# Two-layer encoder with three gated attention branches and squared-ReLU MLP

A Trainium2 kernel in Tile, and a series of changes to it. Each change is traced through the code, then its result is given.

For each of two layers the kernel projects 512 tokens into three attention branches (4 `a`, 4 `c` and 8 `b` heads), gates and sums them, then applies output projection, layer norm and an MLP. Matrix operands are split into `hi` and `lo` float32r parts, and `mm3` adds three products in a PSUM bank. The attention loop walks 64 slots (head, query block): `scores` runs two slots ahead, `turn` and `gather` transpose the probabilities through `tx` and `ptl` tiles, and `settle` and `values` follow one to two heads later. Between slots, `work` pumps the remaining projections and gates as generators paced by `rate`, while `chores` prepares keys and queries. `Stream` loads weight blocks in planned order into two raw slots and four split slots per pool; tracked tile dependencies and slot counts order the engines.

## The inputs

The reference program's inputs, by name, type and shape:

~~~text
x: float32 [1, 512, 1024]
w_in: float32 [2, 1024, 5376]
b_gate: float32 [2, 3072]
q_norm_b: float32 [2, 64]
k_norm_b: float32 [2, 64]
rpb_c: float32 [2, 4, 15, 31]
w_branch_a: float32 [2, 256, 1024]
w_branch_b: float32 [2, 512, 1024]
w_branch_c: float32 [2, 256, 1024]
w_out: float32 [2, 1024, 1024]
ln1_g: float32 [2, 1024]
ln1_b: float32 [2, 1024]
w_up: float32 [2, 1024, 4096]
w_down: float32 [2, 4096, 1024]
ln2_g: float32 [2, 1024]
ln2_b: float32 [2, 1024]
~~~

## The kernel

This version passes the check below.

~~~python
from collections import deque
from contextlib import ExitStack, nullcontext
import numpy as np
import concourse.bass as bass
import concourse.tile as tile
from concourse import mybir
from concourse._compat import with_exitstack
from concourse.masks import make_identity
F32 = mybir.dt.float32
F32R = mybir.dt.float32r
AF = mybir.ActivationFunctionType
ALU = mybir.AluOpType
AX = mybir.AxisListType
P = 128
L = 2
S = 512
D = 1024
FF = 4096
KB = D // P
TB = S // P
HD = 64
GRID_W = 64
ROWS = S // GRID_W
CC = 16
RAWS = 2
AHEAD = 4
FIRST = [1, 1, 0, 0, 0, 0]
SQ = 32
NEG = -1e30
ALPHA = (2 * L) ** 0.25
LN_EPS = 1e-5
RMS_EPS = 1e-6
SCALE = HD ** -0.5
A_CONFIGS = ((128, 1), (512, 4), (2048, 16))
C_KEYS = {0: (0, 2), 1: (0, 3), 2: (1, 4), 3: (2, 4)}
C_OFF = {0: 0, 1: 256, 2: 640, 3: 1024}
C_WID = 1280
LINE = 16
class Split:
    def __init__(self, hi, lo):
        self.hi, self.lo = hi, lo
    def __getitem__(self, i):
        return Split(self.hi[i], self.lo[i])
    def map(self, f):
        return Split(f(self.hi), f(self.lo))
class Work:
    def __init__(self):
        self.queue = deque()
        self.owed = 0.0
    def add(self, *generators):
        self.queue.extend(generators)
    def step(self):
        try:
            return next(self.queue[0])
        except StopIteration:
            self.queue.popleft()
            return 0
    def pump(self, cost):
        self.owed += cost
        while self.queue and self.owed > 0:
            c = self.step()
            if c is None:
                break
            self.owed -= c
        self.owed = min(self.owed, 0.0)
    def finish(self, generator):
        while generator in self.queue:
            if self.step() is None:
                raise RuntimeError("blocked")
    def flush(self):
        while self.queue:
            if self.step() is None:
                raise RuntimeError("blocked")
class Chores:
    def __init__(self):
        self.queue = []
        self.turn = 0
    def add(self, generator):
        self.queue.append([generator, 0])
    def step(self, waits):
        for c in self.queue:
            if waits and c[1] > self.turn:
                continue
            try:
                n = next(c[0])
            except StopIteration:
                self.queue.remove(c)
                return True
            if n is not None:
                c[1] = self.turn + n
                return True
        return False
    def pump(self):
        self.turn += 1
        self.step(True)
        if len(self.queue) > 2:
            self.step(True)
    def flush(self):
        while self.queue:
            if not self.step(False):
                raise RuntimeError("blocked")
@with_exitstack
def encoder(ctx: ExitStack, tc: tile.TileContext, x, x_t, w_qkv, w_c, w_gate, b_gate, qn, kn, rpb,
            w_ba, w_bb, w_bc, w_out, ln1_g, ln1_b, w_up, w_down, ln2_g, ln2_b,
            mask_a, rope_a, rope_b, out):
    nc = tc.nc
    const = ctx.enter_context(tc.tile_pool(name="const", bufs=1))
    wts = ctx.enter_context(tc.tile_pool(name="wts", bufs=1))
    glob = ctx.enter_context(tc.tile_pool(name="glob", bufs=1))
    dram = ctx.enter_context(tc.tile_pool(name="dram", bufs=1, space=bass.MemoryType.DRAM))
    edge = ctx.enter_context(tc.tile_pool(name="edge", bufs=1, side="right"))
    edge.tile([P, LINE // 2], F32, name="edge")
    psum = ctx.enter_context(tc.tile_pool(name="psum", bufs=8, space=bass.MemoryType.PSUM))
    def bank(name):
        return psum.tile([P, 512], F32, tag="ps", name=name)
    def f32(ap):
        return ap.bitcast(F32)
    ident = const.tile([P, P], F32, name="ident")
    make_identity(nc, ident)
    nhalf = const.tile([P, 16], F32, name="nhalf")
    nc.vector.memset(nhalf, -0.5)
    def mm3(ps, lhs, rhs, start, stop):
        nc.tensor.matmul(ps, lhs.hi, rhs.hi, start=start, stop=False)
        nc.tensor.matmul(ps, lhs.hi, rhs.lo, start=False, stop=False)
        nc.tensor.matmul(ps, lhs.lo, rhs.hi, start=False, stop=stop)
    extra = [None]
    def cuts(i):
        return [slice(0, 512), slice(512, 1024)] if i < 2 else [slice(None)]
    class Stream:
        def __init__(self):
            self.todo, self.issued, self.ready = deque(), deque(), deque()
            self.used = [0, 0]
            self.turn, self.burst = 0, 1
            self.split_count = self.issue_count = 0
        def plan(self, srcs, more=None):
            more = more or [0] * len(srcs)
            self.todo.extend(zip(srcs, more))
        def split(self):
            raw, more, _ = self.issued.popleft()
            pool = extra[0] if more else wts
            self.used[more] += 1
            hi = pool.tile([P, 1024], F32R, tag="whi", name="whi", bufs=AHEAD)
            lo = pool.tile([P, 1024], F32R, tag="wlo", name="wlo", bufs=AHEAD)
            for s in cuts(self.split_count):
                nc.scalar.activation(hi[:, s], raw[:, s], AF.Copy)
                nc.vector.tensor_tensor(lo[:, s], raw[:, s], f32(hi[:, s]), op=ALU.subtract)
            self.split_count += 1
            w = Split(hi, lo)
            w.more = more
            self.ready.append(w)
        def issue(self):
            while self.todo and len(self.issued) < RAWS:
                src, more = self.todo.popleft()
                raw = wts.tile([P, 1024], F32, tag="raw", name="raw", bufs=RAWS)
                for s in cuts(self.issue_count):
                    nc.sync.dma_start(raw[:, s], src[:, s])
                self.issue_count += 1
                self.issued.append((raw, more, self.turn))
        def advance(self):
            self.turn += 1
            n = self.burst
            while n and self.issued and self.issued[0][2] < self.turn:
                more = self.issued[0][1]
                if self.used[more] == AHEAD:
                    break
                self.split()
                n -= 1
            self.issue()
        def take(self, k):
            if not self.ready:
                self.issue()
                self.split()
            w = self.ready.popleft()
            self.advance()
            v = w.map(lambda t: t.rearrange("p (k n) -> p k n", k=k))
            v.more = w.more
            return v
        def free(self, w):
            self.used[w.more] -= 1
    stream = Stream()
    def split_psum(dst, ps, scale=None):
        if scale is None:
            nc.scalar.activation(dst.hi, ps, AF.Copy)
            nc.vector.tensor_tensor(dst.lo, ps, f32(dst.hi), op=ALU.subtract)
        else:
            nc.scalar.activation(dst.hi, ps, AF.Copy, scale=scale)
            nc.vector.scalar_tensor_tensor(dst.lo, ps, scale, f32(dst.hi), op0=ALU.mult, op1=ALU.subtract)
    xT = Split(glob.tile([P, TB, KB, P], F32R, name="xTh"), glob.tile([P, TB, KB, P], F32R, name="xTl"))
    def transpose_in(tb, row):
        for g in range(2):
            ps = bank("pst")
            for j in range(4):
                k = 4 * g + j
                nc.tensor.transpose(ps[:, j * P:(j + 1) * P], row[:, k * P:(k + 1) * P], ident)
            split_psum(xT[:, tb, 4 * g:4 * g + 4], ps.rearrange("p (a b) -> p a b", a=4))
    def load_x(pool, src):
        xs = []
        for tb in range(TB):
            t = pool.tile([P, D], F32, tag=f"x{tb}", name="x")
            nc.sync.dma_start(t, src[tb * P:(tb + 1) * P, :])
            xs.append(t)
        return xs
    def add_stats(pool, z, ps, n, scale, st):
        s = slice(n * 512, (n + 1) * 512)
        nc.vector.scalar_tensor_tensor(z[:, s], z[:, s], scale, ps, op0=ALU.mult, op1=ALU.add)
        if st is not None:
            nc.vector.bn_stats(st[:, n], z[:, s])
    def layer_norm(pool, z, st, gb, after=None):
        mv = pool.tile([P, LINE], F32, tag="mv", name="mv", bufs=4)[:, :2]
        nc.vector.bn_aggr(mv, st.rearrange("p a b -> p (a b)"))
        ve = pool.tile([P, LINE], F32, tag="ve", name="ve", bufs=4)[:, :2]
        nc.vector.tensor_scalar(ve[:, :1], mv[:, 1:2], LN_EPS, None, op0=ALU.add)
        nc.gpsimd.tensor_tensor(ve[:, 1:], ve[:, :1], nhalf[:, :1], op=ALU.pow)
        nc.vector.scalar_tensor_tensor(z, z, mv[:, 0:1], gb[:, 0], op0=ALU.subtract, op1=ALU.mult)
        for s in (slice(0, 512), slice(512, 1024)):
            nc.vector.scalar_tensor_tensor(z[:, s], z[:, s], ve[:, 1:], gb[:, 1, s], op0=ALU.mult, op1=ALU.add)
            if after:
                after(s)
    def stats_tile(pool):
        return pool.tile([P, LINE], F32, tag="st", name="st", bufs=4)[:, :12].rearrange("p (a b) -> p a b", a=2)
    def load_gb(pool, g, b):
        t = pool.tile([P, 2, D], F32, tag="gb", name="gb", bufs=1)
        for i, v in enumerate((g, b)):
            nc.sync.dma_start(t[:, i], bass.AP(tensor=v.tensor, offset=v.offset, ap=[[0, P], [1, D]]))
        return t
    ropea = const.tile([P, 2, TB, 16], F32, name="ropea")
    ropeb = const.tile([P, 2, TB, HD], F32, name="ropeb")
    def by_columns(t):
        return t.rearrange("p (r q c) -> p q r c", r=ROWS, q=TB, c=CC)
    def blocks(t):
        return t.rearrange("p (q r c) -> p q r c", r=ROWS, q=TB, c=CC)
    def as_is(t):
        return t
    def attention(l, keep, qk, open_heads):
        work = Work()
        V, raws = {}, {}
        flags = set()
        chores = Chores()
        def value_tile():
            return pool.tile([P, TB, 2, 2 * HD], F32R, tag="v", name="v", bufs=3)
        def put_value(v, ps):
            split_psum(Split(v[..., :HD], v[..., HD:]), ps)
        def raw_tile(name, n):
            raws[name] = qk.tile([P, TB, n], F32, tag="rw", name="rw", bufs=1)
        def project(n, evac, cost, before=None, order=None):
            per = 1024 // n
            nw = KB // per
            w, ps = [], {}
            order = order or [(tb, i) for tb in range(TB) for i in range(nw)]
            for tb, i in order:
                if before:
                    before(tb, i)
                while len(w) <= i:
                    w.append(stream.take(per))
                if i == 0:
                    ps[tb] = bank("psq")[:, :n]
                for j in range(per):
                    k = i * per + j
                    mm3(ps[tb], xT[:, tb, k], w[i][:, j], k == 0, k == KB - 1)
                    yield cost
                if tb == TB - 1:
                    stream.free(w[i])
                if i == nw - 1:
                    evac(tb, ps[tb])
        def a_qk(tb, ps):
            if tb == 0:
                raw_tile("a", 512)
            nc.scalar.activation(raws["a"][:, tb], ps, AF.Copy)
            v = raws["a"][:, tb].rearrange("p (h d) -> p h d", d=HD)
            x1 = v[:, :, 0:16]
            t1 = qk.tile([P, 8, 16], F32, tag="ra1", name="ra1", bufs=1)
            t2 = qk.tile([P, 8, 16], F32, tag="ra2", name="ra2", bufs=1)
            cos = ropea[:, 0, tb][:, None, :].to_broadcast([P, 8, 16])
            s0 = ropea[:, 1, tb, 0:8][:, None, :].to_broadcast([P, 8, 8])
            s1 = ropea[:, 1, tb, 8:16][:, None, :].to_broadcast([P, 8, 8])
            nc.vector.tensor_tensor(t1, x1, cos, op=ALU.mult)
            nc.vector.tensor_tensor(t2[:, :, 0:8], v[:, :, 8:16], s0, op=ALU.mult)
            nc.vector.tensor_tensor(t2[:, :, 8:16], v[:, :, 0:8], s1, op=ALU.mult)
            nc.vector.tensor_tensor(x1, t1, t2, op=ALU.add)
        def a_v(tb, ps):
            if tb == 0:
                V["a"] = [value_tile(), value_tile()]
            for i in range(2):
                put_value(V["a"][i][:, tb], ps[:, i * P:(i + 1) * P].rearrange("p (h d) -> p h d", d=HD))
        def b_kv(tb, ps):
            if tb == 0:
                assert "a1" in flags
                raw_tile("b", 640)
                V["b"] = value_tile()
            nc.scalar.activation(raws["b"][:, tb, 512:], ps[:, :P], AF.Copy)
            put_value(V["b"][:, tb], ps[:, P:].rearrange("p (h d) -> p h d", d=HD))
        def b_q(tb, ps):
            nc.scalar.activation(raws["b"][:, tb, :512], ps, AF.Copy)
            chores.add(norm_rotate(tb))
        def norm_rotate(tb):
            raw = raws["b"][:, tb]
            r = raw.rearrange("p (h d) -> p h d", d=HD)
            sq = pool.tile([P, 10, HD], F32, tag="sq", name="sq", bufs=2)
            nc.scalar.activation(sq, r, AF.Square)
            cs = pool.tile([P, 2, 2, HD], F32, tag="cs", name="cs", bufs=1)
            nc.vector.tensor_tensor(cs, gqk, ropeb[:, :, tb][:, None].to_broadcast([P, 2, 2, HD]), op=ALU.mult)
            yield 1
            ss = pool.tile([P, 2, LINE], F32, tag="ss", name="ss", bufs=2)[:, :, :10]
            nc.vector.tensor_reduce(ss[:, 0], sq, axis=AX.X, op=ALU.add)
            nc.vector.tensor_scalar(ss[:, 0], ss[:, 0], 1.0 / HD, RMS_EPS, op0=ALU.mult, op1=ALU.add)
            nc.gpsimd.tensor_tensor(ss[:, 1], ss[:, 0], nhalf[:, :10], op=ALU.pow)
            yield 2
            nc.vector.tensor_tensor(r, r, ss[:, 1][:, :, None].to_broadcast([P, 10, HD]), op=ALU.mult)
            t2 = pool.tile([P, 10, HD], F32, tag="sq", name="t2", bufs=2)
            spans = ((0, 8), (8, 10))
            for i, (h0, h1) in enumerate(spans):
                r4, t4 = (t[:, h0:h1].rearrange("p h (a b d) -> p h a b d", a=2, b=2) for t in (r, t2))
                sin = cs[:, i, 1].rearrange("p (a b d) -> p a b d", a=2, b=2)
                for b in range(2):
                    nc.gpsimd.tensor_tensor(t4[:, :, :, b], r4[:, :, :, 1 - b],
                                            sin[:, None, :, b].to_broadcast([P, h1 - h0, 2, 16]), op=ALU.mult)
            yield 2
            for i, (h0, h1) in enumerate(spans):
                nc.vector.tensor_tensor(r[:, h0:h1], r[:, h0:h1],
                                        cs[:, i, 0][:, None, :].to_broadcast([P, h1 - h0, HD]), op=ALU.mult)
            nc.vector.tensor_tensor(r, r, t2, op=ALU.add)
            if tb == TB - 1:
                flags.add("b")
        def wide(out, name):
            w = stream.take(KB)
            ps = bank(name)
            out.append(ps)
            for k in range(KB):
                mm3(ps, w[:, k], xT[:, :, k], k == 0, k == KB - 1)
                yield 1
            stream.free(w)
        c_rows = {}
        def c_project(m):
            got = []
            yield from wide(got, "psc")
            c_rows[m] = keep.tile([P, S], F32, tag="t", name="ct", bufs=2)
            nc.scalar.activation(blocks(c_rows[m]), by_columns(got[0]), AF.Copy)
        def c_values(m):
            while m == 0 and "a" not in flags or m == 1 and ("a", 1) not in oT:
                yield None
            V["c", m] = value_tile()
            ps = bank("psv")
            for tb in range(TB):
                nc.tensor.transpose(ps[:, tb * P:(tb + 1) * P], c_rows[m][:, tb * P:(tb + 1) * P], ident)
            put_value(V["c", m], ps.rearrange("p (t h d) -> p t h d", t=TB, d=HD))
            yield 0.5
        pairs = {}
        def transposed(raw, col):
            ps = bank("psk")
            for tb in range(TB):
                nc.tensor.transpose(ps[:, tb * P:(tb + 1) * P], raw[:, tb, col:col + P], ident)
            return ps
        def head_k(ps, h, src=as_is, dst=as_is):
            k = Split(pool.tile([P, S], F32R, tag="kh", name="kh", bufs=3),
                      pool.tile([P, S], F32R, tag="kl", name="kl", bufs=3))
            own = slice(h * HD, (h + 1) * HD)
            for i in (h, 1 - h):
                to = slice(i * HD, (i + 1) * HD)
                nc.scalar.activation(dst(k.hi[to]), src(ps[own]), AF.Copy)
                nc.vector.tensor_tensor(dst(k.lo[to]), src(ps[own]), dst(f32(k.hi[own])), op=ALU.subtract)
            return k
        def head_q(ps, h, src=as_is, dst=as_is):
            q = pool.tile([P, S], F32R, tag="qs", name="qs", bufs=3)
            own, other = (slice(i * HD, (i + 1) * HD) for i in (h, 1 - h))
            nc.scalar.activation(dst(q[own]), src(ps[own]), AF.Copy, scale=SCALE)
            cut = [slice(None)] if src is as_is else [(slice(None), i) for i in range(TB)]
            for i in cut:
                nc.vector.scalar_tensor_tensor(dst(q[other])[i], src(ps[own])[i], SCALE, dst(f32(q[own]))[i],
                                               op0=ALU.mult, op1=ALU.subtract)
            return q
        def c_pair(m):
            got = []
            yield from wide(got, "psc")
            yield from wide(got, "psc")
            chores.add(prepare("c", m, *got, (by_columns, blocks)))
            yield 1
        def prepare(name, m, qt, kt, how=()):
            while name == "c" and ("ac", "ca")[m] not in flags:
                yield None
            ks, qs = [], []
            for i in range(2):
                if kt is not None:
                    ks.append(head_k(kt, i, *how))
                    yield 1
            for i in range(2):
                qs.append(head_q(qt, i, *how))
            if name == "b":
                if kt is not None:
                    pairs["kb"] = ks
                ks = [pairs["kb"][m // 2]] * 2
            pairs[name, m] = ks, qs
            yield 1
        def make_pair(name, m):
            kt = None
            if name == "a":
                qt, kt = transposed(raws["a"], m * P), transposed(raws["a"], 256 + m * P)
            else:
                if m == 0:
                    kt = transposed(raws["b"], 512)
                qt = transposed(raws["b"], m * P)
            flags.add(f"{name}{m}")
            return prepare(name, m, qt, kt)
        bias = {}
        def load_bias(h):
            bias[h] = pool.tile([P, C_WID], F32, tag="bias", name="bias", bufs=2)
            nc.sync.dma_start(bias[h], rpb[l, h])
        def keys_of(name, qb):
            return C_KEYS[qb] if name == "c" else (0, TB)
        def scores(name, h, qb):
            ks, qs = pairs[name, h // 2]
            q, k = qs[h % 2], ks[h % 2]
            k0, k1 = keys_of(name, qb)
            n = (k1 - k0) * P
            ps = bank("pss")[:, :n]
            nc.tensor.matmul(ps, q[:, qb * P:(qb + 1) * P], k.hi[:, k0 * P:k1 * P], start=True, stop=False)
            nc.tensor.matmul(ps, q[:, qb * P:(qb + 1) * P], k.lo[:, k0 * P:k1 * P], start=False, stop=True)
            p = pool.tile([P, S], F32, tag="p", name="p", bufs=3)[:, :n]
            st = pool.tile([P, LINE], F32, tag="stat", name="stat", bufs=4)
            if name == "b":
                s = ps
                nc.vector.tensor_reduce(st[:, 1:2], ps, axis=AX.X, op=ALU.max, negate=True)
                sign = 1.0
            else:
                s = p
                add = maska[:, (3 - qb) * P:(3 - qb) * P + S] if name == "a" else bias[h][:, C_OFF[qb]:C_OFF[qb] + n]
                nc.vector.tensor_tensor_reduce(s, ps, add, -1.0, 3e38, ALU.add, ALU.min, st[:, 1:2])
                sign = -1.0
            nc.scalar.activation(p, s, AF.Exp, bias=st[:, 1:2], scale=sign, accum_out=st[:, 2:3])
            def normalize():
                nc.vector.reciprocal(st[:, 3:4], st[:, 2:3])
                nc.gpsimd.tensor_scalar(p, p, st[:, 3:4], 1.0, op0=ALU.mult, op1=ALU.mult)
            return p, normalize
        squares, parts = {}, {}
        def turn(name, h, qb, p):
            if qb == 0:
                n = len(squares)
                sq = pool.tile([P, 4, TB, TB, SQ], F32, tag=f"tx{n % 3}", name="tx", bufs=1)
                squares[name, h] = n, sq
                for kb in range(TB):
                    q0, q1 = keys_of(name, kb)
                    for a, b in ((0, q0), (q1, TB)):
                        if a < b:
                            nc.gpsimd.memset(sq[:, :, kb, a:b], 0.0)
            k0, k1 = keys_of(name, qb)
            nc.vector.transpose(squares[name, h][1][:, :, k0:k1, qb].rearrange("p j k b -> p k j b"),
                                p.rearrange("p (k j a) -> p k j a", j=4, a=SQ))
        def gather(name, h, queues):
            n, sq = squares[name, h]
            lo = pool.tile([P, 4, TB, P], F32R, tag=f"ptl{n % 2}", name="ptl", bufs=1)
            parts[name, h] = Split(None, lo)
            for m in range(16):
                i, j = m % 4, m // 4
                queues[m % len(queues)].dma_start(f32(lo)[j * SQ:(j + 1) * SQ, i],
                                                  sq[i * SQ:(i + 1) * SQ, j].rearrange("a k q b -> a k (q b)"))
        def chosen(t, q0, q1):
            return t.rearrange("p i (q b) -> p i q b", q=TB)[:, :, q0:q1]
        def settle(name, h, kbs, engines=(nc.gpsimd, nc.gpsimd)):
            pt = parts[name, h]
            if pt.hi is None:
                pt.hi = pool.tile([P, 4, TB, P], F32R, tag=f"tx{squares[name, h][0] % 3}", name="pth", bufs=1)
            for kb in kbs:
                q = keys_of(name, kb)
                hi, lo = chosen(pt.hi[:, :, kb], *q), chosen(pt.lo[:, :, kb], *q)
                nc.scalar.activation(hi, f32(lo), AF.Copy)
                engines[kb % 2].tensor_tensor(lo, f32(lo), f32(hi), op=ALU.subtract)
        oT = {}
        def values(name, h):
            v = {"a": lambda: V["a"][h // 2][:, :, h % 2], "b": lambda: V["b"][:, :, h // 4],
                 "c": lambda: V["c", h // 2][:, :, h % 2]}[name]()
            pt = parts.pop((name, h))
            po = bank("pso")
            order = (1, 2, 0, 3) if name == "c" else range(TB)
            for i, kb in enumerate(order):
                q0, q1 = keys_of(name, kb)
                to = chosen(po.rearrange("p (i r) -> p i r", i=4), q0, q1)
                for n, part in enumerate((pt.hi, pt.lo)):
                    nc.tensor.matmul(to, v[:, kb], chosen(part[:, :, kb], q0, q1), start=(i, n) == (0, 0),
                                     stop=(i, n) == (TB - 1, 1), skip_group_check=True)
            half = (h % 2) * HD
            if half == 0:
                oT["part"] = pool.tile([P, S], F32, tag="of", name="of", bufs=1)
            of = oT["part"]
            dst, a, b = of[half:half + HD], po[:HD], po[HD:]
            if name == "c":
                to = dst.rearrange("p (i r q c) -> p i r q c", i=4, r=2, q=TB)
                cut = [(lambda t, r=r: t.rearrange("p (i q r c) -> p i r q c", i=4, q=TB, r=2)[:, :, r], to[:, :, r])
                       for r in range(2)]
            else:
                cut = [(lambda t: t.rearrange("p (i q b) -> p i q b", i=4, q=TB), dst.rearrange("p (q i b) -> p i q b", q=TB, i=4))]
            for f, to in cut:
                nc.scalar.activation(to, f(a), AF.Copy)
                nc.vector.tensor_tensor(to, to, f(b), op=ALU.add)
            if half:
                m = h // 2
                slot = {"a": (0, 1), "c": (2, 3), "b": (4, 0, 1, 2)}[name][m]
                o = Split(keep.tile([P, S], F32R, tag=f"oh{slot}", name="oh", bufs=1),
                          keep.tile([P, S], F32R, tag=f"ol{slot}", name="ol", bufs=1))
                split_psum(o, of)
                oT[name, m] = o
        merged = [None] * KB
        def gate(br, m, out):
            got = []
            yield from wide(got, "psg")
            j = br * KB + m
            nc.scalar.activation(out, got[0], AF.Tanh, bias=hb[:, j:j + 1], scale=0.5)
        def gates_a(ms):
            for m in ms:
                merged[m] = keep.tile([P, S], F32, tag=f"mg{m}", name="mg", bufs=1)
                yield from gate(0, m, merged[m])
        wbr = {}
        def branch(name, m, t):
            nk = 4 if name == "b" else 2
            per = 8 // nk
            if m % per == 0:
                wbr[name] = stream.take(8)
            w = wbr[name]
            ps = bank("psb")
            for k in range(nk):
                mm3(ps, w[:, (m % per) * nk + k], oT[name, k], k == 0, k == nk - 1)
                yield 1
            if m % per == per - 1:
                stream.free(w)
            nc.vector.scalar_tensor_tensor(t, t, 1.0, ps, op0=ALU.add, op1=ALU.mult)
        def branch_a():
            for m in range(KB):
                yield from branch("a", m, merged[m])
        def half_gate(name, m):
            t = keep.tile([P, S], F32, tag="t", name="t", bufs=2)
            yield from gate({"b": 1, "c": 2}[name], m, t)
            return t
        def gated(name, m, t=None):
            if t is None:
                t = yield from half_gate(name, m)
            yield from branch(name, m, t)
            nc.gpsimd.tensor_tensor(merged[m], merged[m], t, op=ALU.add)
        def branch_c():
            ts = []
            for m in range(KB + 1):
                if m < KB:
                    ts.append((yield from half_gate("c", m)))
                if m:
                    while ("c", 1) not in oT:
                        yield None
                    yield from gated("c", m - 1, ts[m - 1])
        g = lambda br, ms: [w_gate[l, br * KB + m] for m in ms]
        stream.plan(g(0, (0, 1)) + [w_qkv[l, i] for i in (10, 11)])
        stream.plan([w_c[l, i] for i in (0, 2, 4, 1, 3)])
        stream.plan([w_qkv[l, i] for i in (6, 7, 8, 9)] + [w_c[l, 5]])
        stream.plan(g(0, range(2, 8)) + [w_ba[l, 0], w_ba[l, 1]])
        for m in range(KB):
            stream.plan(g(2, [m]) + ([w_bc[l, m // 4]] if m in (1, 5) else []))
        cp = [c_pair(0), c_pair(1)]
        bq = project(512, b_q, 1)
        def before(tb, i):
            if l == 0:
                if i == 0 and tb < 2:
                    late.popleft()()
                if (tb, i) in ((0, 3), (1, 3)):
                    late.popleft()()
            elif i == 0 and tb in (1, 2):
                late.popleft()()
        order = None
        if l == 0:
            order = [(tb, i) for i in range(4) for tb in range(2)] + [(tb, i) for tb in (2, 3) for i in range(4)]
        work.add(project(512, a_qk, 1, before, order))
        with tc.manual_schedule() if l == 0 else nullcontext():
            work.flush()
        pool = open_heads()
        hb = keep.tile([P, 4 * KB], F32, tag="hb", name="hb")[:, :3 * KB]
        nc.sync.dma_start(hb, b_gate[l])
        nc.vector.tensor_scalar(hb, hb, 0.5, None, op0=ALU.mult)
        gqk = pool.tile([P, 2, 2, HD], F32, tag="gqk", name="gqk", bufs=1)
        for i, w in enumerate((qn, kn)):
            nc.sync.dma_start(gqk[:, i], bass.AP(tensor=w.tensor, offset=w[l].offset, ap=[[0, P], [HD, 2], [1, HD]]))
        if l == 0:
            nc.sync.dma_start(ropeb, rope_b)
        maska = pool.tile([P, 3 * P + S], F32, tag="bias", name="maska", bufs=2)
        nc.sync.dma_start(maska, mask_a)
        work.add(project(256, a_v, 0.5))
        work.pump(4)
        chores.add(make_pair("a", 0))
        while chores.queue:
            chores.pump()
            work.pump(2)
        work.flush()
        load_bias(0)
        work.add(gates_a((0, 1)), project(256, b_kv, 0.5), cp[0], c_project(0), cp[1], c_values(0), bq,
                 c_project(1), gates_a((2,)), c_values(1), gates_a(range(3, 8)), branch_a(), branch_c())
        slots = [(name, h, qb) for name, n in (("a", 4), ("c", 4), ("b", 8)) for h in range(n) for qb in range(TB)]
        rate = {"a": 2.1, "c": 2.75, "b": 1.5}
        def need(key):
            if key[:2] == ("c", 0) or key[:2] == ("c", 2):
                work.finish(cp[key[1] // 2])
            if key == ("b", 0):
                work.finish(bq)
            if key[1] % 2 == 0 and (key[0], key[1] // 2) not in pairs:
                if key == ("b", 0) and "b0" not in flags:
                    chores.flush()
                    chores.add(make_pair("b", 0))
                chores.flush()
        probs = deque()
        def ahead(i):
            if i < len(slots):
                nxt = slots[i]
                if nxt[2] == 0:
                    need(nxt[:2])
                p, normalize = scores(*nxt)
                probs.append(p)
                if nxt[2] == TB - 1:
                    flags.add(nxt[0] + "abcdefgh"[nxt[1]])
                return normalize
            return lambda: None
        ahead(0)()
        ahead(1)()
        for i, (name, h, qb) in enumerate(slots):
            normalize = ahead(i + 2)
            chores.pump()
            work.pump(rate[name])
            normalize()
            turn(name, h, qb, probs.popleft())
            if qb == TB - 1:
                gather(name, h, (nc.sync,) if i < len(slots) - 1 else (nc.sync, nc.scalar))
                if i > TB:
                    settle(*slots[i - TB][:2], (0, 1))
            if qb in (0, 1) and i >= 2 * TB:
                at = slots[i - 2 * TB][:2]
                if qb == 0:
                    settle(*at, (2, 3))
                else:
                    values(*at)
                    if at == ("a", 1):
                        flags.add("a")
            if name == "a" and h == 1 and qb == 0:
                chores.add(make_pair("a", 1))
            if qb == 2 and (name, h) in (("a", 3), ("c", 0), ("c", 1)):
                load_bias(1 if name == "a" else h + 2)
            if "b" in flags and "cc" in flags and "b0" not in flags:
                chores.add(make_pair("b", 0))
            if name == "b" and h % 2 == 1 and h < 7 and qb == 0:
                chores.add(make_pair("b", h // 2 + 1))
            chores.pump()
            work.pump(rate[name])
        work.flush()
        stream.plan(g(1, (0, 1)) + [w_bb[l, 0]])
        stream.plan([a for m in range(2, KB) for a in g(1, [m]) + ([w_bb[l, m // 2]] if m % 2 else [])])
        def drain(gen):
            while True:
                try:
                    next(gen)
                except StopIteration as e:
                    return e.value
        def tail():
            a, b = slots[-1 - TB][:2], slots[-1][:2]
            settle(*a, (2, 3))
            ts = [drain(half_gate("b", 0))]
            values(*a)
            settle(*b, range(TB), (nc.vector, nc.gpsimd))
            ts.append(drain(half_gate("b", 1)))
            values(*b)
            for m in range(KB):
                drain(gated("b", m, ts[m]))
                if m + 2 < KB:
                    ts.append(drain(half_gate("b", m + 2)))
                yield merged[m]
        return tail
    def token_major(lhs, n_k, half_done, done, between=None):
        ps = [[bank("psd") for _ in range(2)] for _ in range(TB)]
        held = []
        def step(k, w, tb, n):
            mm3(ps[tb][n], lhs[k][:, tb * P:(tb + 1) * P], w[:, n], k == 0, k == n_k - 1)
        for k in range(n_k):
            w = stream.take(2)
            if k < n_k - 4:
                for tb in range(TB):
                    for n in range(2):
                        step(k, w, tb, n)
                stream.free(w)
            else:
                held.append((k, w))
        for tb in range(TB):
            for n in range(2):
                for k, w in held:
                    step(k, w, tb, n)
                half_done(tb, n, ps[tb][n])
                if n == 0 and between:
                    between(tb)
            done(tb)
        for k, w in held:
            stream.free(w)
    late = deque()
    x_dram = x
    right = ExitStack()
    xp = right.enter_context(tc.tile_pool(name="x", bufs=1, side="right", reuse_waits="tile"))
    extra[0] = right.enter_context(tc.tile_pool(name="early", bufs=1, side="right", reuse_waits="tile"))
    stream.plan([w_qkv[0, i] for i in range(6)], FIRST)
    def split_x(tb, t, cut):
        for s in cut:
            nc.scalar.activation(xT.hi[:, tb, s], t[:, s], AF.Copy)
            nc.vector.tensor_tensor(xT.lo[:, tb, s], t[:, s], f32(xT.hi[:, tb, s]), op=ALU.subtract)
    for tb in range(TB):
        t = xp.tile([P, KB, P], F32, tag=f"x{tb}", name="xt")
        cut = [slice(0, 4), slice(4, 8)] if tb == 0 else [slice(0, 8)]
        for s in cut:
            nc.sync.dma_start(t[:, s], x_t[tb, :, s])
        late.append(lambda tb=tb, t=t, cut=cut: split_x(tb, t, cut))
        if tb == 0:
            stream.issue()
    nc.sync.dma_start(ropea, rope_a)
    for l in range(L):
        with ExitStack() as left:
            def pool(stack, name, side="left"):
                return stack.enter_context(tc.tile_pool(name=f"{name}{l}", bufs=1, side=side, reuse_waits="tile"))
            keep = pool(left, "keep")
            with ExitStack() as inner:
                def open_heads():
                    right.close()
                    return pool(inner, "heads")
                tail = attention(l, keep, pool(inner, "qk"), open_heads)()
                sums = [next(tail)]
            xp = pool(right, "x", "right")
            extra[0] = pool(right, "wts", "right")
            stream.plan([w_out[l, k] for k in range(KB)], [0, 1] * 4)
            for half in range(2):
                stream.plan([w_up[l, half * 16 + m] for m in range(16)], [0, 1] * 8)
                stream.plan([w_down[l, half * 16 + m] for m in range(16)], [0, 1] * 8)
            if l < L - 1:
                stream.plan([w_qkv[l + 1, i] for i in range(6)], FIRST)
            with ExitStack() as inner:
                mix = pool(inner, "mix", "right")
                gb = load_gb(mix, ln1_g[l], ln1_b[l])
                xs = load_x(xp, x_dram)
                mg = []
                for m in range(KB):
                    if m:
                        sums.append(next(tail))
                    t = Split(mix.tile([P, S], F32R, tag=f"mh{m}", name="mh"),
                              mix.tile([P, S], F32R, tag=f"ml{m}", name="ml"))
                    split_psum(t, sums[m], scale=0.5)
                    mg.append(t)
                left.close()
                st = [stats_tile(mix) for _ in range(TB)]
                def half_done(tb, n, ps):
                    add_stats(mix, xs[tb], ps, n, ALPHA, st[tb])
                def done(tb):
                    layer_norm(mix, xs[tb], st[tb], gb)
                    late.append(lambda: transpose_in(tb, xs[tb]))
                def between(tb):
                    if tb > 1:
                        late.popleft()()
                stream.burst = 2
                token_major(mg, KB, half_done, done, between)
                stream.burst = 1
            mlp = pool(left, "mlp")
            gb = load_gb(mlp, ln2_g[l], ln2_b[l])
            if l < L - 1:
                x_dram = dram.tile([S, D], F32, name="x_dram")
            for half in range(2):
                hid = []
                def hidden(m, ps):
                    r = mlp.tile([P, S], F32, tag="r", name="r", bufs=2)
                    nc.scalar.activation(r, ps, AF.Relu)
                    nc.vector.tensor_tensor(r, r, r, op=ALU.mult)
                    t = Split(mlp.tile([P, S], F32R, tag=f"hh{m}", name="hh"),
                              mlp.tile([P, S], F32R, tag=f"hl{m}", name="hl"))
                    split_psum(t, r)
                    hid.append(t)
                for m0 in range(0, 16, 4):
                    cut = [(0, 2), (2, 4)] if half == 0 and m0 == 0 else [(0, 4)]
                    ws, ps = [], []
                    for a, b in cut:
                        for i in range(4):
                            if a == 0:
                                ws.append(stream.take(KB))
                                ps.append(bank("psu"))
                            for k in range(KB):
                                mm3(ps[i][:, a * P:b * P], ws[i][:, k], xT[:, a:b, k], k == 0, k == KB - 1)
                            if b == TB:
                                stream.free(ws[i])
                                hidden(m0 + i, ps[i])
                            elif i in (0, 2):
                                late.popleft()()
                st = [stats_tile(mlp) for _ in range(TB)]
                def half_done(tb, n, ps):
                    add_stats(mlp, xs[tb], ps, n, 1.0 if half else ALPHA, st[tb] if half else None)
                def done(tb):
                    if not half:
                        return
                    z = xs[tb]
                    dst = (out if l == L - 1 else x_dram)[tb * P:(tb + 1) * P, :]
                    layer_norm(mlp, z, st[tb], gb, lambda s: nc.sync.dma_start(dst[:, s], z[:, s]))
                    if l < L - 1:
                        late.append(lambda: transpose_in(tb, z))
                def between(tb):
                    if half and l < L - 1 and tb > 1:
                        late.popleft()()
                stream.burst = 1 + half
                token_major(hid, 16, half_done, done, between)
                stream.burst = 1
    right.close()
def _tables():
    pos = np.arange(S)
    d = np.arange(3 * P + S)[None, :] - 3 * P - np.arange(P)[:, None]
    count = np.zeros(d.shape)
    for window, dil in A_CONFIGS:
        radius = window // (2 * dil)
        count += (d % dil == 0) & (np.abs(d) <= radius * dil)
    mask_a = np.where(count > 0, np.log(np.maximum(count, 1)), NEG).astype(np.float32)
    def angles(p, half, theta):
        inv = np.float32(theta) ** (-np.arange(half, dtype=np.float32) / np.float32(half))
        return (p.astype(np.float32)[:, None] * inv.astype(np.float32)[None, :]).astype(np.float32)
    def table(*angs):
        cos = np.concatenate([np.concatenate([np.cos(a)] * 2, -1) for a in angs], -1)
        sin = np.concatenate([np.concatenate([-np.sin(a), np.sin(a)], -1) for a in angs], -1)
        t = np.stack([cos, sin]).astype(np.float32)
        return np.ascontiguousarray(t.reshape(2, TB, P, -1).transpose(2, 0, 1, 3))
    rope_a = table(angles(pos, 8, 500000.0))
    rope_b = table(angles(pos // GRID_W, 16, 10000.0), angles(pos % GRID_W, 16, 10000.0))
    q = np.arange(TB)[:, None, None]
    c = (q * CC + np.arange(CC)[None, None, :])
    r = np.arange(ROWS)[None, :, None]
    cq = np.broadcast_to(c, (TB, ROWS, CC)).reshape(TB, P)
    rq = np.broadcast_to(r, (TB, ROWS, CC)).reshape(TB, P)
    c0 = np.clip(cq - CC // 2, 0, GRID_W - CC)
    idx = []
    for qb in range(TB):
        k0, k1 = C_KEYS[qb]
        ck, rk = cq[k0:k1].reshape(-1), rq[k0:k1].reshape(-1)
        ok = (ck[None] >= c0[qb][:, None]) & (ck[None] < c0[qb][:, None] + CC)
        at = (rk[None] - rq[qb][:, None] + 7) * 31 + np.clip(ck[None] - cq[qb][:, None] + 15, 0, 30)
        idx.append(np.where(ok, at, 15 * 31))
    return mask_a, rope_a, rope_b, np.concatenate(idx, -1)
def _by_features(w, n):
    k, m = w.shape
    return w.reshape(k // P, P, m // n, n).transpose(2, 1, 0, 3).reshape(m // n, P, -1)
def _by_rows(w, n):
    k = w.shape[0]
    per = 1024 // n
    return w.reshape(k // P // per, per, P, n).transpose(0, 2, 1, 3).reshape(-1, P, 1024)
def _swap(g):
    return np.stack([g, g.reshape(-1, 2, 2, 16)[:, :, ::-1].reshape(g.shape)], 1)
def kernel(x, w_in, b_gate, q_norm_b, k_norm_b, rpb_c, w_branch_a, w_branch_b, w_branch_c, w_out,
           ln1_g, ln1_b, w_up, w_down, ln2_g, ln2_b):
    import concourse.bacc as bacc
    from concourse.bass_utils import run_bass_kernel_spmd
    given = {k: np.asarray(v) for k, v in locals().items() if k not in ("bacc", "run_bass_kernel_spmd")}
    w_in = given["w_in"]
    mask_a, rope_a, rope_b, idx = _tables()
    cuts = {"a_qk": (0, 512), "a_v": (512, 768), "b_q": (768, 1280), "b_kv": (1280, 1536)}
    flat = given["rpb_c"].reshape(L, 4, -1)
    flat = np.concatenate([flat, np.full((L, 4, 1), NEG, flat.dtype)], -1)
    def branch(w):
        k = w.shape[0]
        m = 8 // (k // P)
        return w.reshape(k // P, P, 8 // m, m, P).transpose(2, 1, 3, 0, 4).reshape(-1, P, 1024)
    arrays = {
        "x": given["x"].reshape(S, D),
        "x_t": given["x"].reshape(TB, P, KB, P).transpose(0, 3, 2, 1),
        "w_qkv": np.stack([np.concatenate([_by_rows(w[:, a:b], b - a) for a, b in cuts.values()]) for w in w_in]),
        "w_c": np.stack([_by_features(w[:, 1536:2304], P) for w in w_in]),
        "w_gate": np.stack([_by_features(w[:, 2304:], P) for w in w_in]),
        "b_gate": given["b_gate"].reshape(L, 24, P).transpose(0, 2, 1),
        "qn": _swap(given["q_norm_b"]),
        "kn": _swap(given["k_norm_b"]),
        "rpb": flat[:, :, idx],
        "w_ba": np.stack([branch(w) for w in given["w_branch_a"]]),
        "w_bb": np.stack([branch(w) for w in given["w_branch_b"]]),
        "w_bc": np.stack([branch(w) for w in given["w_branch_c"]]),
        "w_out": given["w_out"].reshape(L, KB, P, D),
        "ln1_g": given["ln1_g"], "ln1_b": given["ln1_b"],
        "w_up": np.stack([_by_features(w, P) for w in given["w_up"]]),
        "w_down": given["w_down"].reshape(L, FF // P, P, D),
        "ln2_g": given["ln2_g"], "ln2_b": given["ln2_b"],
        "mask_a": mask_a, "rope_a": rope_a, "rope_b": rope_b,
    }
    arrays = {f"in_{k}": np.ascontiguousarray(v) for k, v in arrays.items()}
    nc = bacc.Bacc("TRN2", target_bir_lowering=False, num_devices=1, dynamic_dma_scratch_size=1024)
    args = [nc.dram_tensor(k, v.shape, mybir.dt.from_np(v.dtype), kind="ExternalInput").ap() for k, v in arrays.items()]
    args.append(nc.dram_tensor("out", (S, D), F32, kind="ExternalOutput").ap())
    with tile.TileContext(nc) as tc:
        encoder(tc, *args)
    r = run_bass_kernel_spmd(nc, [arrays], core_ids=[0])
    return r.results[0]["out"].reshape(1, S, D)
~~~

## The check

Each version is built for the chip and then run in the instruction-level simulator with its race detector on. The run must end, and the outputs must be finite and agree with the reference within bounds. A version can fail by a data race (a PSUM bank conflict among them), a semaphore race, a deadlock, NaN or inf, wrong values, a read of memory that it has not written, or a refusal by the build. The simulator fills memory that was never written with NaN and refuses most reads of bytes that still belong to an earlier tile. Tile gives a tile its slot at its first write; tiles of one tag take their slots in the order in which the code first writes them, while other ready work may be reordered; a deadlock over slots is found when the kernel is built.

## Change 1, to the kernel above

~~~diff
--- before.py
+++ after.py
@@ -23,6 +23,7 @@
 ROWS = S // GRID_W
 CC = 16
 RAWS = 2
+ORDERED = {mybir.EngineType.PE, mybir.EngineType.SP}
 AHEAD = 4
 FIRST = [1, 1, 0, 0, 0, 0]
 SQ = 32
@@ -131,6 +132,7 @@
             self.todo, self.issued, self.ready = deque(), deque(), deque()
             self.used = [0, 0]
             self.turn, self.burst = 0, 1
+            self.lead = False
             self.split_count = self.issue_count = 0
         def plan(self, srcs, more=None):
             more = more or [0] * len(srcs)
@@ -159,13 +161,16 @@
         def advance(self):
             self.turn += 1
             n = self.burst
+            if self.lead:
+                self.issue()
             while n and self.issued and self.issued[0][2] < self.turn:
                 more = self.issued[0][1]
                 if self.used[more] == AHEAD:
                     break
                 self.split()
                 n -= 1
-            self.issue()
+            if not self.lead:
+                self.issue()
         def take(self, k):
             if not self.ready:
                 self.issue()
@@ -610,37 +615,37 @@
                     flags.add(nxt[0] + "abcdefgh"[nxt[1]])
                 return normalize
             return lambda: None
-        ahead(0)()
-        ahead(1)()
-        for i, (name, h, qb) in enumerate(slots):
-            normalize = ahead(i + 2)
-            chores.pump()
-            work.pump(rate[name])
-            normalize()
-            turn(name, h, qb, probs.popleft())
-            if qb == TB - 1:
-                gather(name, h, (nc.sync,) if i < len(slots) - 1 else (nc.sync, nc.scalar))
-                if i > TB:
-                    settle(*slots[i - TB][:2], (0, 1))
-            if qb in (0, 1) and i >= 2 * TB:
-                at = slots[i - 2 * TB][:2]
-                if qb == 0:
-                    settle(*at, (2, 3))
-                else:
-                    values(*at)
-                    if at == ("a", 1):
-                        flags.add("a")
-            if name == "a" and h == 1 and qb == 0:
-                chores.add(make_pair("a", 1))
-            if qb == 2 and (name, h) in (("a", 3), ("c", 0), ("c", 1)):
-                load_bias(1 if name == "a" else h + 2)
-            if "b" in flags and "cc" in flags and "b0" not in flags:
-                chores.add(make_pair("b", 0))
-            if name == "b" and h % 2 == 1 and h < 7 and qb == 0:
-                chores.add(make_pair("b", h // 2 + 1))
-            chores.pump()
-            work.pump(rate[name])
-        work.flush()
+        stream.lead = True
+        with tc.manual_schedule(engines=ORDERED):
+            ahead(0)()
+            ahead(1)()
+            for i, (name, h, qb) in enumerate(slots):
+                normalize = ahead(i + 2)
+                chores.pump()
+                work.pump(rate[name])
+                normalize()
+                turn(name, h, qb, probs.popleft())
+                if qb == TB - 1:
+                    gather(name, h, (nc.sync,) if i < len(slots) - 1 else (nc.sync, nc.scalar))
+                if qb < TB - 1 and i >= 2 * TB:
+                    at = slots[i - 2 * TB][:2]
+                    if qb < 2:
+                        settle(*at, ((0, 1), (2, 3))[qb])
+                    else:
+                        values(*at)
+                        if at == ("a", 1):
+                            flags.add("a")
+                if name == "a" and h == 1 and qb == 0:
+                    chores.add(make_pair("a", 1))
+                if qb == 2 and (name, h) in (("a", 3), ("c", 0), ("c", 1)):
+                    load_bias(1 if name == "a" else h + 2)
+                if "b" in flags and "cc" in flags and "b0" not in flags:
+                    chores.add(make_pair("b", 0))
+                if name == "b" and h % 2 == 1 and h < 7 and qb == 0:
+                    chores.add(make_pair("b", h // 2 + 1))
+                chores.pump()
+                work.pump(rate[name])
+            work.flush()
         stream.plan(g(1, (0, 1)) + [w_bb[l, 0]])
         stream.plan([a for m in range(2, KB) for a in g(1, [m]) + ([w_bb[l, m // 2]] if m % 2 else [])])
         def drain(gen):
@@ -651,17 +656,21 @@
                     return e.value
         def tail():
             a, b = slots[-1 - TB][:2], slots[-1][:2]
-            settle(*a, (2, 3))
-            ts = [drain(half_gate("b", 0))]
-            values(*a)
-            settle(*b, range(TB), (nc.vector, nc.gpsimd))
-            ts.append(drain(half_gate("b", 1)))
-            values(*b)
+            ts = []
+            with tc.manual_schedule(engines=ORDERED):
+                settle(*a, range(TB))
+                ts.append(drain(half_gate("b", 0)))
+                values(*a)
+                settle(*b, range(TB), (nc.vector, nc.gpsimd))
+                ts.append(drain(half_gate("b", 1)))
+                values(*b)
             for m in range(KB):
-                drain(gated("b", m, ts[m]))
-                if m + 2 < KB:
-                    ts.append(drain(half_gate("b", m + 2)))
+                with tc.manual_schedule():
+                    drain(gated("b", m, ts[m]))
+                    if m + 2 < KB:
+                        ts.append(drain(half_gate("b", m + 2)))
                 yield merged[m]
+            stream.lead = False
         return tail
     def token_major(lhs, n_k, half_done, done, between=None):
         ps = [[bank("psd") for _ in range(2)] for _ in range(TB)]
~~~

This change holds the PE and SP queues to program order through the slot loop, holds all engines in the tail's per-`m` loop, lets `Stream.advance` issue before splitting, and moves `settle` and `values` to later slots. Two things are to be checked: whether every `ptl` and `tx` tile is last read before its slot's next owner needs it, and whether no instruction in a fixed queue waits on a later one.

In `turn`, head n (0 to 15) fills `sq` in tag `tx{n % 3}` during slots 4n to 4n+3, and `gather` at 4n+3 reads it into `ptl{n % 2}`. The new lines call `settle` at slots 4n+8 and 4n+9 and `values` at 4n+10. The next `ptl` owner is head n+2, gathered at 4n+11; the next `tx` owner is head n+3, at 4n+12. Heads 14 and 15 are settled whole in `tail`. Each last read precedes the next owner.

On SP, `load_bias` at slots 14, 18 and 22 replaces tiles whose last `scores` were traced in iterations 13, 17 and 21. `issue` refills a raw slot only after `split` has popped its tile.

On PE, a bank's readers are traced with it, except the `psk` or `psc` banks awaiting `prepare`. At most four of those plus one being filled are open, of eight. The one-slot `cs` is written on DVE, which `ORDERED` leaves free. In the tail's loop, `half_gate("b", m + 2)` takes the `t` slot that the Pool add of pass m, traced before it, releases. No fixed queue waits on a later entry.

Verdict: it passes the check.

Result: the version passed the check.

## Change 2, to the kernel above

~~~diff
--- before.py
+++ after.py
@@ -336,7 +336,7 @@
             c_rows[m] = keep.tile([P, S], F32, tag="t", name="ct", bufs=2)
             nc.scalar.activation(blocks(c_rows[m]), by_columns(got[0]), AF.Copy)
         def c_values(m):
-            while m == 0 and "a" not in flags or m == 1 and ("a", 1) not in oT:
+            while m == 0 and "a" not in flags:
                 yield None
             V["c", m] = value_tile()
             ps = bank("psv")
@@ -414,7 +414,7 @@
             ps = bank("pss")[:, :n]
             nc.tensor.matmul(ps, q[:, qb * P:(qb + 1) * P], k.hi[:, k0 * P:k1 * P], start=True, stop=False)
             nc.tensor.matmul(ps, q[:, qb * P:(qb + 1) * P], k.lo[:, k0 * P:k1 * P], start=False, stop=True)
-            p = pool.tile([P, S], F32, tag="p", name="p", bufs=3)[:, :n]
+            p = pool.tile([P, S], F32, tag="p", name="p", bufs=4)[:, :n]
             st = pool.tile([P, LINE], F32, tag="stat", name="stat", bufs=4)
             if name == "b":
                 s = ps
~~~

This change drops the condition that makes `c_values(1)` wait for `("a", 1)` in `oT`, and gives the `p` tag four slots instead of three. Two things are to be checked: whether `values("a", 3)` has read `V["a"][1]` before `V["c", 1]` needs that slot of tag `v`, and whether the `heads` pool with the additional `p` tile still fits in SBUF beside the other open pools.

Tag `v` has three slots, first written in the order `V["a"][0]`, `V["a"][1]`, `V["b"]`, `V["c", 0]`, `V["c", 1]`. The generators queued ahead of `c_values(1)` cost 122.5. Sixteen `a` slots pump 67.2 and each `c` slot pumps 5.5, so it is reached in iteration 26. `values("a", 3)` is traced in iteration 21, so the reads of `V["a"][1]` come first and this place holds.

In KiB per partition, `heads` holds `v` 12, `sq` 5, `cs` 1, `ss` 0.25, `kh`, `kl` and `qs` 18, `gqk` 1, `bias` 10, `stat` 0.25, three `tx` 24, two `ptl` 16, `of` 2, and `p` now 4 × 2 = 8. The sum is 97.5.

After `right.close()` the pools beside it are `const` 3.06, `wts` 40, `glob` 32, `edge` 0.03, `keep` 40.13 and `qk` 11: 126.2. The Trainium skill's page "SBUF — State Buffer" gives 224 KiB active per partition, less DMA scratch, here `dynamic_dma_scratch_size=1024`. At most 223 − 126.2 = 96.8 remain, so the pool of 97.5 cannot be placed.

Verdict: the build refuses it.

Result: the version was refused by the build.

~~~text
ValueError: Not enough space for pool "heads0" with 97.5 kb per partition, max_allocated=0 in MemoryType.SB. There was 96.625 kb per partition left
  Pool allocated at kernel.py:712
  line 880, in kernel: encoder(tc, *args)
~~~

## Change 3, on top of change 1

~~~diff
--- before.py
+++ after.py
@@ -539,21 +539,15 @@
             yield from branch(name, m, t)
             nc.gpsimd.tensor_tensor(merged[m], merged[m], t, op=ALU.add)
         def branch_c():
-            ts = []
-            for m in range(KB + 1):
-                if m < KB:
-                    ts.append((yield from half_gate("c", m)))
-                if m:
-                    while ("c", 1) not in oT:
-                        yield None
-                    yield from gated("c", m - 1, ts[m - 1])
+            for m in range(KB):
+                yield from gated("c", m)
         g = lambda br, ms: [w_gate[l, br * KB + m] for m in ms]
         stream.plan(g(0, (0, 1)) + [w_qkv[l, i] for i in (10, 11)])
         stream.plan([w_c[l, i] for i in (0, 2, 4, 1, 3)])
         stream.plan([w_qkv[l, i] for i in (6, 7, 8, 9)] + [w_c[l, 5]])
         stream.plan(g(0, range(2, 8)) + [w_ba[l, 0], w_ba[l, 1]])
         for m in range(KB):
-            stream.plan(g(2, [m]) + ([w_bc[l, m // 4]] if m in (1, 5) else []))
+            stream.plan(g(2, [m]) + ([w_bc[l, m // 4]] if m % 4 == 0 else []))
         cp = [c_pair(0), c_pair(1)]
         bq = project(512, b_q, 1)
         def before(tb, i):
@@ -665,7 +659,7 @@
                 ts.append(drain(half_gate("b", 1)))
                 values(*b)
             for m in range(KB):
-                with tc.manual_schedule():
+                with tc.manual_schedule(engines=ORDERED):
                     drain(gated("b", m, ts[m]))
                     if m + 2 < KB:
                         ts.append(drain(half_gate("b", m + 2)))
~~~

This change makes `branch_c` run `gated("c", m)` one `m` at a time without waiting for `oT`, moves `w_bc` in the plan, and fixes only PE and SP in the tail's loop. Two things are to be checked: whether `oT["c", 0]` and `oT["c", 1]` exist when `branch` first reads them, and whether each `stream.take` returns the gate or `w_bc` block its caller expects.

In the version it starts from, `values` for head n is traced at slot 4n+10, so `oT["c", 0]` (head 5) is set at slot 30 and `oT["c", 1]` (head 7) at slot 38. The generators ahead of `branch_c` cost 16 + 16 + 17 + 8 + 17 + 0.5 + 32 + 8 + 8 + 0.5 + 40 + 16 = 179, and the first gate costs 8, so `branch` first reads `oT` past 187.

When slot 38 calls `values`, the pumps have been given 67.2 + 88 + 18 + 1.5 = 174.7, overshot by at most one step. `work.finish` adds nothing: `cp[0]`, `cp[1]` and `bq` end at 49, 74 and 106.5, and are needed at 58.8, 100.2 and 144.2. Both entries exist.

`gated("c", m)` takes gate m, then `branch` takes a `w_bc` block when `m % per == 0`, with per = 8 // 2 = 4. The takes are gate 0, `w_bc` 0, gates 1 to 4, `w_bc` 1, gates 5 to 7. The condition `m % 4 == 0` plans exactly this sequence. In the tail's loop, the `t` slot that `half_gate("b", m + 2)` needs is still released by the Pool add of pass m, which waits on PE work traced before that gate.

Verdict: it passes the check.

Result: the version passed the check.

## Change 4, to the kernel above

~~~diff
--- before.py
+++ after.py
@@ -548,7 +548,7 @@
         stream.plan([w_qkv[l, i] for i in (6, 7, 8, 9)] + [w_c[l, 5]])
         stream.plan(g(0, range(2, 8)) + [w_ba[l, 0], w_ba[l, 1]])
         for m in range(KB):
-            stream.plan(g(2, [m]) + ([w_bc[l, m // 4]] if m in (1, 5) else []))
+            stream.plan(g(2, [m]) + ([w_bc[l, m // 4]] if m % 4 == 0 else []))
         cp = [c_pair(0), c_pair(1)]
         bq = project(512, b_q, 1)
         def before(tb, i):
@@ -587,7 +587,7 @@
         work.add(gates_a((0, 1)), project(256, b_kv, 0.5), cp[0], c_project(0), cp[1], c_values(0), bq,
                  c_project(1), gates_a((2,)), c_values(1), gates_a(range(3, 8)), branch_a(), branch_c())
         slots = [(name, h, qb) for name, n in (("a", 4), ("c", 4), ("b", 8)) for h in range(n) for qb in range(TB)]
-        rate = {"a": 2.1, "c": 2.75, "b": 1.5}
+        rate = {"a": 2.1, "c": 2.85, "b": 1.6}
         def need(key):
             if key[:2] == ("c", 0) or key[:2] == ("c", 2):
                 work.finish(cp[key[1] // 2])
~~~

This change plans each `w_bc` block after the gate blocks for `m` 0 and 4 rather than 1 and 5, and raises `rate` for the `c` and `b` heads. Two things are to be checked: whether the order in which `half_gate` and `branch` call `stream.take` inside `branch_c` matches the planned order, and whether at the new pace every `V`, `pairs` and `oT` entry exists before its reader is traced.

`branch_c` is untouched: it runs `half_gate("c", m)` and then `gated("c", m - 1, ts[m - 1])`. `branch` takes a `w_bc` block when `m % per == 0`, with per = 8 // 2 = 4. The takes are therefore gate 0, gate 1, `w_bc` 0, gates 2 to 5, `w_bc` 1, gates 6 and 7. The new plan delivers gate 0, `w_bc` 0, gates 1 to 4, `w_bc` 1, gates 5 to 7.

`take` pops `ready` by position, and both kinds are [P, 1024] blocks viewed with k = 8, so nothing objects. Gates 1 and 5 are computed from `w_bc` blocks; the `c` branch for m 0 to 3 is multiplied by gate block 1, and for m 4 to 7 by gate block 5.

At the new pace `c_values` runs in iterations 17 and 25, before `values` reads at 25 and 33. `need` flushes `chores` before a missing pair is read, and `branch_c` yields `None` until `("c", 1)` is in `oT`. That place holds, yet every `merged[m]` receives a wrong `c` term, so the output is wrong without any race.

Verdict: it gives wrong values.

Result: the version gave wrong values.

~~~text
output 0 (1, 512, 1024): relative error 7.476e-02 (under 2e-2 is asked for); farthest at (0, 425, 278): -0.2581532299518585 for 0.37256452441215515
~~~

## Change 5, on top of change 1

~~~diff
--- before.py
+++ after.py
@@ -665,7 +665,7 @@
                 ts.append(drain(half_gate("b", 1)))
                 values(*b)
             for m in range(KB):
-                with tc.manual_schedule():
+                with tc.manual_schedule(engines=ORDERED):
                     drain(gated("b", m, ts[m]))
                     if m + 2 < KB:
                         ts.append(drain(half_gate("b", m + 2)))
~~~

This change narrows the manual schedule around each `m` of the tail's loop from all engines to PE and SP, so other engines may reorder. Two things are to be checked: whether the two slots of tag `t` pass between `half_gate` and `gated` without a circular wait against the fixed PE order, and whether `split_psum` reads each `merged[m]` only after its `nc.gpsimd.tensor_tensor` add.

Before the loop, `half_gate("b", 0)` and `half_gate("b", 1)` fill both slots of tag `t`. Pass m traces `branch` (4 × 3 matmuls), the DVE `scalar_tensor_tensor` on `t`, the Pool add, and then `half_gate("b", m + 2)`, whose ACT `AF.Tanh` writes the slot of `ts[m]`.

That slot is released by the Pool add of pass m, which waits on the DVE op, which waits on the matmuls of `branch` m. These stand on PE ahead of the new gate's 24 matmuls. In this loop PE does not touch `t`, and a waiting `AF.Tanh` holds one `psg` bank of eight, so the next `branch` has a bank. The chain ends in earlier PE work and no circle forms.

`merged[m]` is its own tile, tag `mg{m}` of `keep`, kept until `left.close()`. `yield merged[m]` comes after `drain(gated("b", m, ts[m]))`, so the add is traced before `split_psum(t, sums[m], scale=0.5)`. The tracked read-after-write on that tile holds ACT and DVE behind Pool, whichever other instructions they reorder.

Verdict: it passes the check.

Result: the version passed the check.

## Change 6, on top of change 5

~~~diff
--- before.py
+++ after.py
@@ -616,7 +616,7 @@
                 return normalize
             return lambda: None
         stream.lead = True
-        with tc.manual_schedule(engines=ORDERED):
+        with tc.manual_schedule():
             ahead(0)()
             ahead(1)()
             for i, (name, h, qb) in enumerate(slots):
~~~

This change extends the slot loop's manual schedule from PE and SP to all engines, so ACT, DVE and Pool also follow program order there. Two things are to be checked: whether each `norm_rotate` has traced its last read of `cs`, which has one buffer, before the next one writes `cs`, and whether `head_k` finds a free `kh` and `kl` slot without waiting on a later instruction.

`b_q` adds one `norm_rotate` per token block. The work ahead of `bq` costs 74.5 and the `a` slots pump 67.2, so `bq` runs in `c` slots at 2.75 per pump. A block is 8 steps, so successive chores are added at most three pumps apart, with one chore turn per pump. A chore whose first step runs at turn T yields 1, 2, 2, so its fourth step is no earlier than T+5. The second block's chore is queued by T+3 of the first block's and takes its first step by T+4, while the earlier one is held back.

That first step has DVE write a new `cs`. The tag has one slot, held by the earlier `cs` until its cosine product, which reads `cs[:, i, 0]` on DVE in the fourth step. DVE now keeps program order: the write waits for a read queued behind it, and the read cannot pass the write. The queue is stuck.

`kh` and `kl` have three slots and a pair uses two. `prepare` for `c` waits for `"ac"` or `"ca"`, which frees the second slot, so that place holds.

Verdict: it deadlocks.

Result: the version deadlocked.

~~~text
DeadlockException: Deadlock detected!
Tile cs_1386 (needed by I-1387, InstTensorTensor from kernel.py::306) is waiting for a slot of tag 'cs' (without tag= or offset=, a tile's tag is its name) of pool 'heads0' (bufs=1); all of that tag's slots are held by cs_1338.
Tile bias_1475 (needed by I-1476, InstDMACopy from kernel.py::411) is waiting for a slot of tag 'bias' (without tag= or offset=, a tile's tag is its name) of pool 'heads0' (bufs=2); all of that tag's slots are held by bias_1088, bias_1278.
If the tiles on a line above must be live at the same time, raise bufs= for their tag or give some of them another tag.
  line 888, in kernel: with tile.TileContext(nc) as tc:
~~~

## Change 7, on top of change 5

~~~diff
--- before.py
+++ after.py
@@ -657,7 +657,7 @@
         def tail():
             a, b = slots[-1 - TB][:2], slots[-1][:2]
             ts = []
-            with tc.manual_schedule(engines=ORDERED):
+            with tc.manual_schedule():
                 settle(*a, range(TB))
                 ts.append(drain(half_gate("b", 0)))
                 values(*a)
~~~

This change extends the manual schedule around the tail's last `settle` and `values` calls and first two gates from PE and SP to all engines. Two things are to be checked: whether the `whi` and `wlo` splits that `half_gate` triggers wait on nothing later in the ACT or DVE order, and whether each `pth` tile's `tx` slot is released by instructions already traced when `settle` first writes it.

When `work.flush()` returns, every planned block has been taken and freed, so `ready` is empty and `used[0]` is 0. The first `half_gate` issues two raw DMAs and splits gate 0; `advance` then issues a third and splits gate 1. The second gate's `take` splits `w_bb` block 0. That makes three splits for four `whi` and `wlo` slots, whose earlier readers are PE matmuls traced in the slot loop. Each split's raw DMA is traced before it, and the third DMA follows gate 0's ACT copies and DVE subtractions. Each `AF.Tanh` waits on `wide`, fed by splits ahead of it on ACT.

`settle(*a, range(TB))` handles head 14, tag `tx2`, and the later `settle` head 15, tag `tx0`. Those slots hold each head's `sq`, last read by the `gather` DMAs of slots 59 and 63, both traced in the loop.

The one-slot `of` was last read in `values` for head 13 at slot 62, and tag `t` is released by Pool adds of `branch_c`. Every wait points backwards.

Verdict: it passes the check.

Result: the version passed the check.
